# A change to a kernel

A Trainium2 kernel in raw Bass. Each change is traced through the code before it is run; then its result is given, and at the end why.

## The inputs

From the reference program:

~~~python
D_MODEL = 1024
BATCH = 1
SEQ = 1024
DEPTH = 1
DEC_BATCH = 8
DEC_SEQ = 16
PAST_LEN = 512
CHUNK = 64
SB_HEADS = 8
SB_HEAD_DIM = 64
SB_WIDTH = SB_HEADS * SB_HEAD_DIM
SB_Q_BLOCK = 128
HG_HEADS = 4
HG_KEY_DIM = 128
HG_VAL_DIM = 128
HG_KEY_WIDTH = HG_HEADS * HG_KEY_DIM
HG_VAL_WIDTH = HG_HEADS * HG_VAL_DIM
HG_BLOCK = 16
NORM_EPS = 1e-6
IN_SIZES = (SB_WIDTH, SB_WIDTH, SB_WIDTH, SB_WIDTH,
            HG_KEY_WIDTH, HG_KEY_WIDTH, HG_VAL_WIDTH, HG_VAL_WIDTH,
            D_MODEL, D_MODEL)
IN_WIDTH = sum(IN_SIZES)
kernel_name = 'stickbreak_hgrn2_streaming_step'
_drawn_inputs = setup_inputs
def setup_inputs(seed: int = 0) -> dict:
    key = jax.random.key(seed)
    ks = jax.random.split(key, 16)
    f32 = jnp.float32
    nrm = lambda k, shape: jax.random.normal(k, shape, f32)
    return {
        'x_prompt': nrm(ks[0], (BATCH, SEQ, D_MODEL)),
        'x_sample': nrm(ks[1], (DEC_BATCH, DEC_SEQ, D_MODEL)),
        'cache_sb_k': nrm(ks[2], (DEPTH, DEC_BATCH, PAST_LEN, SB_HEADS, SB_HEAD_DIM)),
        'cache_sb_v': nrm(ks[3], (DEPTH, DEC_BATCH, PAST_LEN, SB_HEADS, SB_HEAD_DIM)),
        'state_hgrn': 0.5 * nrm(ks[4], (DEPTH, DEC_BATCH, HG_HEADS, HG_KEY_DIM, HG_VAL_DIM)),
        'g_pre': 1.0 + 0.02 * nrm(ks[5], (DEPTH, D_MODEL)),
        'w_in': nrm(ks[6], (DEPTH, D_MODEL, IN_WIDTH)) * D_MODEL ** -0.5,
        'b_gate': 0.02 * nrm(ks[7], (DEPTH, 2 * D_MODEL)),
        'hg_lb_raw': 0.1 * nrm(ks[8], (DEPTH + 1, HG_KEY_WIDTH)),
        'hg_norm_g': 1.0 + 0.02 * nrm(ks[9], (DEPTH, HG_HEADS, HG_VAL_DIM)),
        'w_branch_a': nrm(ks[10], (DEPTH, SB_WIDTH, D_MODEL)) * SB_WIDTH ** -0.5,
        'w_branch_b': nrm(ks[11], (DEPTH, HG_VAL_WIDTH, D_MODEL)) * HG_VAL_WIDTH ** -0.5,
        'w_out': nrm(ks[12], (DEPTH, D_MODEL, D_MODEL)) * D_MODEL ** -0.5,
        'g_post': 1.0 + 0.02 * nrm(ks[13], (DEPTH, D_MODEL)),
    }
def setup_inputs(seed=0):
    import zlib
    import numpy as np
    out = dict(_drawn_inputs(seed))
    spreads = {}
    factors = {}
    for name, (base, spread) in spreads.items():
        noise = np.random.default_rng([zlib.crc32(name.encode()), seed]).standard_normal(out[name].shape)
        drawn = base * np.exp(spread * noise) if base else spread * noise
        out[name] = jnp.asarray(drawn.astype(out[name].dtype))
    for name, factor in factors.items():
        out[name] = (out[name] * factor).astype(out[name].dtype)
    return out
~~~

## The kernel

This version passes the check below. Parts that the changes do not touch are left out, as marked.

~~~python
from contextlib import ExitStack
import numpy as np
import concourse.bass as bass
from concourse import mybir
F32 = mybir.dt.float32
F32R = mybir.dt.float32r
ALU = mybir.AluOpType
ACT = mybir.ActivationFunctionType
P = 128
D = 1024
SEQ, STREAMS, DSEQ, PAST = 1024, 8, 16, 512
TOK = SEQ + STREAMS * DSEQ
WIN = 384
NW = TOK // WIN
KT_N = D // P
# ... lines 16 to 18 left out
NS = 24
PIECES = 3
EPS = 1e-6
BIG = 3.0e38
BLK = 32
NBLK = SEQ // BLK
NT = TOK // P
GATE_G0 = 4 * 2 * PAIRS
OUT_G0 = GATE_G0 + 3 * 8
# ... lines 28 to 46 left out
DIAGS = diagonals_until(NS - 1)
def sums_until(n):
    return sum(STEPS[i][1] > 0 for i in range(n + 1))
SUMS = sums_until(NS - 1)
def spread(weights, total):
    out, acc, done = [], 0.0, 0
    for w in weights:
        acc += w
        upto = int(round(total * acc / sum(weights)))
        out.append(list(range(done, upto)))
        done = upto
    return out
# ... lines 59 to 65 stand in the diff
for _dm in range(3, 8):
    MERGE += [("gate", _dm, 0), ("gate", _dm, 1), ("branch", _dm, 0)]
def gate_window_no(dm, kind, w):
    return 3 * GATE_G0 + 6 * dm + 3 * kind + w
def win_of(g):
    if g < GATE_G0:
        return 3 * g
    if g >= OUT_G0:
        return OUT_W0 + 3 * (g - OUT_G0)
    what, dm, kind = MERGE[g - GATE_G0]
    assert what == "gate"
    return gate_window_no(dm, kind, 0)
GATE_B_SLOT = (8, 7, 6, 8, 7, 8, 7, 8)
def slot_user_before(dm, kind):
# ... lines 80 to 85 stand in the diff
    return divmod(n, 3) if n < 18 else (6 + n % 2, (n - 18) // 2)
def tile_rank(n):
    wd, j, _ = STEPS[n]
    return 4 * wd + 3 - j
# ... lines 90 to 93 left out
SPLITS, SUM_SPLITS = rows_until(NS - 1), sum_rows_until(NS - 1)
SW = PAST + P
# ... lines 96 to 100 left out
def build(nc, xT, wch, ckT, cv, st, c1, c2, yT, okT, ov, osp, oss, spill):
    with ExitStack() as ctx:
# ... lines 103 to 124 left out
        xh, _ = take("xh", [P, KT_N, TOK], F32R)
# ... lines 126 to 137 left out
        stage, slots = [], {}
# ... lines 139 to 144 left out
        qT, kT, zA, v_nat, hq, kb, lf, i_nat, zB = stage
# ... lines 146 to 160 left out
        bm, _ = take("bm", [P, NBLK + STREAMS])
        be, _ = take("be", [P, NBLK + STREAMS])
        gg, _ = take("gg", [P, NBLK + STREAMS])
        em, _ = take("em", [P, STREAMS])
# ... lines 165 to 175 left out
        Es = place("Es", [P, 2, SW])
        CUs = place("CUs", [P, 2, SW])
        As = place("As", [P, 5, 256])
        EK = place("EK", [P, TOK])
        EQ = place("EQ", [P, TOK])
# ... lines 181 to 214 left out
        bank = [ctx.enter_context(nc.psum_tensor(f"bank{i}", [P, 512], F32)) for i in range(8)]
        CH, Z, OB, TB, XB = bank[0:2], bank[2:5], bank[5], bank[6], bank[7]
# ... lines 217 to 221 left out
        ident = cst(C1, k1, "ident")
        bgate, lbraw, hgn, gpre, gpost, eps_col = (cst(C1, k1, n) for n in ("bgate", "lbraw", "hgn", "gpre", "gpost", "eps"))
        negtri, negones, causal, hgmask, hgmask_s, smask, reset, reset_s, rows4, rows8 = (
# ... lines 225 to 248 left out
        s_lf = sem("forget_log")
# ... lines 250 to 283 left out
        s_cs = sem("sample_log_weights")
        s_as = sem("sample_weights")
        s_asm = sem("sample_weights_masked")
        s_ast = sem("sample_weights_turned")
        s_ate = sem("sample_weights_turned_in_sbuf")
# ... lines 289 to 292 left out
        s_scan = sem("decay_scanned")
        s_bmc = sem("block_ends_copied")
        s_A = sem("decay_centred")
        s_ge = sem("block_decay_log")
        s_EX = sem("decay_exp")
# ... lines 298 to 332 left out
        s_mg = sem("merged")
        s_mh = sem("merged_high")
        s_ml = sem("merged_low")
# ... lines 336 to 347 left out
        def need(eng, s, v):
            if v > 0:
                eng.wait_ge(s, v)
# ... lines 351 to 372 left out
        def _(sp):
# ... lines 374 to 395 left out
            for p in range(PAIRS):
# ... lines 397 to 401 left out
                else:
                    sp.wait_ge(s_xlo, NW * 4)
                    sp.wait_ge(s_xsa, NW * 3)
# ... lines 405 to 407 left out
                sp.wait_ge(s_qk, NS * (p + 1))
# ... lines 409 to 411 left out
                sp.dma_start(spill[p, :, 0:SEQ], zA[:, 0:SEQ]).then_inc(s_spA, 16)
# ... lines 413 to 416 left out
                sp.dma_start(spill[p, :, SEQ:TOK], zAs[:, :]).then_inc(s_spA, 16)
# ... lines 418 to 426 left out
                sp.wait_ge(s_ch, NBLK * (p + 1))
                sp.dma_start(osp[p], St[NBLK % 8][:, :]).then_inc(s_so, 16)
# ... lines 429 to 437 left out
            sp.wait_ge(s_spA, 32 * PAIRS)
            sp.wait_ge(s_spB, 16 * PAIRS)
            for t in range(3, 8):
# ... lines 441 to 447 stand in the diff
                    if lo < 6:
                        sp.wait_ge(s_yo, 2 * w + lo // 3 + 1)
                    else:
                        sp.wait_ge(s_yo3, w + 1)
                    r = slice(lo, hi)
                    sp.dma_start(yT[:, r, w * WIN:(w + 1) * WIN], yb[:, r, w * WIN:(w + 1) * WIN]).then_inc(s_out, 16)
            sp.wait_ge(s_out, 16 * 3 * NW)
# ... lines 455 to 459 left out
        def _(pe):
            def product(g, w, q, n=None):
                n = win_of(g) + w if n is None else n
# ... lines 463 to 467 left out
                for m in range(8 * q, 8 * q + 8):
                    k, part = m // 3, m % 3
                    if g == 0 and part == 0:
# ... lines 471 to 479 stand in the diff
                                         start=(m == 0), stop=(m == 23))
                    if m == 23:
                        i.then_inc(s_win, 1)
            def transpose_window(n, idx, src):
                pe.wait_ge(s_ev, n + 1)
                need(pe, s_te, idx)
                for t in range(3):
                    i = nc.tensor.transpose(TB[:, t * P:(t + 1) * P], src[:, t * P:(t + 1) * P], ident)
# ... lines 488 to 515 left out
            for p in range(PAIRS):
# ... lines 517 to 520 left out
                for n in range(B_STEPS):
# ... lines 522 to 536 left out
                    if 2 <= n <= NS + 1:
# ... lines 538 to 540 left out
                        def add(weights, rows, lo):
# ... lines 542 to 588 left out
                for m in range(A_STEPS):
                    if m == 0:
# ... lines 591 to 593 left out
                        for g in range(2):
                            own = qbd[:, 4 * g:4 * g + 4, :, :].rearrange("p i h t -> p (i h t)")
                            i = nc.tensor.matmul(Z[2][:, P * g:P * g + P], own, kTs[:, :], start=True, stop=True)
                        i.then_inc(s_zs, 1)
                        for g in range(2):
                            for r in range(4):
                                q = qbd[:, 4 * g + r, :, :].rearrange("p h t -> p (h t)")
                                i = nc.tensor.matmul(Z[g][32 * r:32 * r + 32, :], q, KT_[:, 4 * g + r, :], start=True, stop=True)
                            i.then_inc(s_zs, 1)
                    if m == 1:
# ... lines 604 to 611 stand in the diff
                        for g in range(2):
                            nc.tensor.matmul(OB[:, P * g:P * g + P], As[:, 4, P * g:P * g + P], vs[:, :], start=(g == 0), stop=True,
                                             skip_group_check=True)
                        pe.wait_ge(s_kv[1], 16 * (p + 1))
                        for j in (3, 2, 1, 0):
                            for n in range(STREAMS):
                                g, r = divmod(n, 4)
                                i = nc.tensor.matmul(OB[32 * r:32 * r + 32, P * g:P * g + P], As[:, j, 32 * n:32 * n + 32],
                                                     V_[:, n, j, :], start=False, stop=True, skip_group_check=True)
                        i.then_inc(s_os, 1)
                    if m == 3:
                        pe.wait_ge(s_oso, p + 1)
                        for g in range(2):
                            i = nc.tensor.transpose(OB[:, 2 * P + P * g:2 * P + P * g + P], Os[:, P * g:P * g + P], ident)
                        i.then_inc(s_ost, 1)
                    if m >= 3:
                        c = m - 3
                        pieces, mid = A_PIECES[m], len(A_PIECES[m]) // 2
# ... lines 630 to 633 left out
                        if c < NT:
# ... lines 635 to 639 left out
                            nc.tensor.transpose(XB[:, 0:P], lf[:, c * P:(c + 1) * P], ident).then_inc(s_kt, 1)
# ... lines 641 to 647 left out
                        if 1 <= c <= NT:
# ... lines 649 to 653 left out
                            if b < 8:
                                if b >= 2:
                                    pe.wait_ge(s_ch, NBLK * p + 4 * (b - 1))
                                updates = ((Z[b % 2], b % 2),)
                            else:
                                pe.wait_ge(s_ch, NBLK * (p + 1))
# ... lines 660 to 669 left out
                        if 2 <= c <= NT + 1:
# ... lines 671 to 680 left out
                            if b < 8:
                                for s in range(4):
                                    nb = 4 * b + s
                                    if nb:
                                        pe.wait_ge(s_ch, NBLK * p + nb)
# ... lines 686 to 714 left out
            for g in range(GATE_G0 + 4, OUT_G0):
# ... lines 716 to 725 left out
                for w in range(NW):
# ... lines 727 to 729 left out
                    for half, bk in ((0, UA[n % 2]), (1, UB[n % 2])):
                        for m in range(12):
                            t, part = 4 * half + m // 3, m % 3
# ... lines 733 to 761 left out
        def _(act):
# ... lines 763 to 783 left out
            def window_attention(pp, w12):
                c, w = prologue_window(w12) if pp == 0 else divmod(w12, 3)
                n = win_of(8 * pp if pp else 0) + w12
                cols = slice(w * WIN, (w + 1) * WIN)
# ... lines 788 to 813 left out
            def window_recurrence(p, w12):
                c, w = divmod(w12, 3)
                n = win_of(4 + 8 * p) + w12
                cols = slice(w * WIN, (w + 1) * WIN)
# ... lines 818 to 838 left out
            def window_gate(dm, kind, w):
# ... lines 840 to 849 left out
                nc.scalar.activation(s, s, ACT.Exp, scale=-1.0).then_inc(s_sig, 1)
            def gate_slot_free(dm, kind):
                if dm < 2:
                    act.wait_ge(s_qk, NS * PAIRS)
                    act.wait_ge(s_av, NS * PAIRS)
# ... lines 855 to 862 left out
            def gated_high(t):
                act.wait_ge(s_gr[t], 16)
                nc.scalar.activation(gh[:, ROW_OF[t], :], graw[:, ROW_OF[t], :], ACT.Copy).then_inc(s_gh, 1)
# ... lines 866 to 878 left out
            nc.scalar.activation(lbv[:, 1:3, :], lbv[:, 1:3, :], ACT.Exp).then_inc(s_lbe, 1)
            act.wait_ge(s_lb, 6)
            nc.scalar.activation(lbv[:, 4, :], lbv[:, 4, :], ACT.Ln).then_inc(s_lbe, 1)
            for w in range(NW):
                act.wait_ge(s_xms, w + 1)
                need(act, s_xn, KT_N * w)
                nc.scalar.activation(xrs[:, :], Z[w][:, 0:WIN], ACT.Ln, scale=-1.0 / D, bias=eps_col).then_inc(s_xln, 1)
                act.wait_ge(s_xln, w + 1)
                nc.scalar.activation(xrs[:, :], xrs[:, :], ACT.Exp, scale=-0.5).then_inc(s_xrs, 1)
# ... lines 888 to 890 left out
                for r in range(4):
                    act.wait_ge(s_xn, KT_N * w + 2 * r + 2)
                    nc.scalar.activation(xh[:, 2 * r:2 * r + 2, w * WIN:(w + 1) * WIN], xw[w][:, 2 * r:2 * r + 2, :],
                                         ACT.Copy).then_inc(s_xhi, 1)
# ... lines 895 to 907 left out
            for p in range(PAIRS):
                recurrence_over(act, p - 1, norm=False)
                late = []
                for n in range(B_STEPS):
                    if n < NS:
# ... lines 913 to 916 left out
                        nc.scalar.activation(E[n % 3][:, c0:QW], Z[n % 3][:, c0:QW], ACT.Exp).then_inc(s_E, 1)
                        act.wait_ge(s_E, t + 1)
                        nc.scalar.activation(E[n % 3][:, c0:QW], E[n % 3][:, c0:QW], ACT.Ln, bias=1.0).then_inc(s_L, 1)
                    if 2 <= n <= NS + 1:
# ... lines 921 to 926 left out
                        nc.scalar.activation(Aw[m % 2][:, c0:QW], Z[m % 3][:, c0:QW], ACT.Exp).then_inc(s_a, 1)
# ... lines 928 to 935 left out
                for m in range(A_STEPS):
                    if m == 0:
                        parts = [(Es[:, :, PAST:SW], Z[2][:, 0:256].rearrange("r (g c) -> r g c", g=2))]
                        parts += [(Es[:, g, 0:PAST], Z[g][:, :]) for g in range(2)]
                        for r, (e, z) in enumerate(parts):
                            act.wait_ge(s_zs, 3 * p + r + 1)
# ... lines 942 to 961 stand in the diff
                            act.wait_ge(s_kt, NT * p + c + 1)
                            need(act, s_KV, NT * p + c - 1 if c >= 2 else 0)
                            nc.scalar.activation(kendH[c % 2][:, :], XB[:, 0:P], ACT.Copy).then_inc(s_kn, 1)
                        for g in range(3):
                            if c == MS_STEP[g]:
# ... lines 967 to 969 left out
                                nc.scalar.activation(HRS[g][:, 0:n], XB[:, 0:n], ACT.Ln, scale=-1.0 / P, bias=eps_col).then_inc(s_hl, 1)
                                act.wait_ge(s_hl, 3 * p + g + 1)
                                nc.scalar.activation(HRS[g][:, 0:n], HRS[g][:, 0:n], ACT.Exp, scale=-0.5).then_inc(s_hr, 1)
                        if c in OUT_STEP:
                            g = OUT_STEP.index(c)
# ... lines 975 to 977 left out
                            nc.scalar.activation(OC[g][:, 0:n], OB[:, 0:n], ACT.Copy).then_inc(s_oc, 1)
# ... lines 979 to 988 left out
                    if p == PAIRS - 1 and m in RELOAD_STEPS:
                        gated_high(RELOAD_STEPS.index(m))
            for kind in range(2):
                for w in range(NW):
# ... lines 993 to 999 left out
                        gated_high(t)
            for dm in range(3, 8):
                for kind in range(2):
# ... lines 1003 to 1015 stand in the diff
                act.wait_ge(s_yl, w + 1)
                nc.scalar.activation(yrs[w][:, :], yrs[w][:, :], ACT.Exp, scale=-0.5).then_inc(s_yr, 1)
            act.wait_ge(s_u, 24)
            for n in range(3 * KT_N):
# ... lines 1020 to 1024 left out
                nc.scalar.activation(yb[:, k, w * WIN:(w + 1) * WIN], CH[n % 2][:, 0:WIN], ACT.Copy,
                                     scale=gpost[:, k:k + 1]).then_inc(s_ev, 1)
# ... lines 1027 to 1030 left out
        def _(dve):
            V = nc.vector
            def split_weights(g):
# ... lines 1034 to 1037 left out
                V.tensor_tensor(wl[g % 3][:, :, :], wr[g % 3][:, :, :], wh[g % 2][:, :, :].bitcast(F32),
                                ALU.subtract).then_inc(s_wlo, 1)
# ... lines 1040 to 1048 left out
            def low_parts(pp, what):
                dve.wait_ge(s_qkh, 6 * pp + (2, 6)[what])
                if what == 0:
                    for h in range(2):
                        own, other = slice(DH * h, DH * h + DH), slice(DH * (1 - h), DH * (1 - h) + DH)
                        V.tensor_tensor(KS[h][other, :], kT[own, 0:SEQ], KS[h][own, :].bitcast(F32), ALU.subtract).then_inc(s_qkl, 1)
# ... lines 1055 to 1057 left out
                for n, (h, dst) in enumerate(((1, 1), (1, 0), (0, 1), (0, 0))):
                    own, to = slice(DH * h, DH * h + DH), slice(DH * dst, DH * dst + DH)
                    if n >= 2:
                        dve.wait_ge(s_qkl, 6 * pp + 2 + n)
                    V.tensor_tensor(QL[h][to, :], qT[own, 0:SEQ], QS[h][own, :].bitcast(F32), ALU.subtract).then_inc(s_qkl, 1)
            def turn_attention(pp, w12):
                c, w = divmod(w12, 3)
                if c == 2:
                    turned(6 * pp + w, v_nat[:, w * WIN:(w + 1) * WIN], ((s_av, NS * pp), (s_vout, 16 * pp), (s_cp, 5 * pp)))
            def window_recurrence(p, w12):
                c, w = divmod(w12, 3)
                if w == 0:
                    split_weights(4 + 8 * p + c + 1)
            def turn_recurrence(p, w12):
# ... lines 1072 to 1077 stand in the diff
                for b in range(blocks):
                    i = V.scalar_tensor_tensor(imaskL[:, b0 + b, :], i_nat[:, c * P:(c + 1) * P], rows[:, b:b + 1],
                                               imaskH[:, b0 + b, :].bitcast(F32), ALU.mult, ALU.subtract)
                i.then_inc(s_iml, 1)
            def gated_low(t):
                dve.wait_ge(s_gh, t + 1)
                r = graw[:, ROW_OF[t], :]
                V.tensor_tensor(gl[:, ROW_OF[t], :], r, gh[:, ROW_OF[t], :].bitcast(F32), ALU.subtract).then_inc(s_gl, 1)
            for r in range(1, 4):
                dve.wait_ge(s_xsq, r + 1)
                need(dve, s_xsa, r - 1)
                V.tensor_tensor(xsa[0][:, :, :], xsa[0][:, :, :], xsq[r % 2][:, :, :], ALU.add).then_inc(s_xsa, 1)
            dve.wait_ge(s_c, 32)
            V.memset(qbd[:, :, :, :], 0.0).then_inc(s_qz, 1)
            V.tensor_scalar(ngate[:, :], bgate, -1.0, None, ALU.mult)
            V.tensor_tensor(lbv[:, 0, :], lbraw[:, 0:4], lbraw[:, 4:8], ALU.max).then_inc(s_lb, 1)
            dve.wait_ge(s_lb, 1)
            for r in range(2):
                V.tensor_tensor(lbv[:, 1 + r, :], lbraw[:, 4 * r:4 * r + 4], lbv[:, 0, :], ALU.subtract).then_inc(s_lb, 1)
            dve.wait_ge(s_lbe, 1)
            V.tensor_tensor(lbv[:, 3, :], lbv[:, 1, :], lbv[:, 2, :], ALU.add).then_inc(s_lb, 1)
# ... lines 1099 to 1101 left out
            V.tensor_tensor(lbv[:, 4, :], lbv[:, 2, :], lbv[:, 3, :], ALU.mult).then_inc(s_lb, 1)
# ... lines 1103 to 1106 left out
            V.tensor_copy(smask, OB[:, 0:256]).then_inc(s_cr, 1)
            for w in range(NW):
                def low(r):
                    dve.wait_ge(s_xhi, 4 * w + r + 1)
                    t, cols = slice(2 * r, 2 * r + 2), slice(w * WIN, (w + 1) * WIN)
                    V.tensor_tensor(xl[:, t, cols], xw[w][:, t, :], xh[:, t, cols].bitcast(F32), ALU.subtract).then_inc(s_xlo, 1)
                dve.wait_ge(s_xrs, w + 1)
                for k in range(KT_N):
                    V.scalar_tensor_tensor(xw[w][:, k, :], xw[w][:, k, :], gpre[:, k:k + 1], xrs[:, 0:WIN],
                                           ALU.mult, ALU.mult).then_inc(s_xn, 1)
# ... lines 1117 to 1129 left out
            for p in range(PAIRS):
                recurrence_over(dve, p - 1, norm=False)
                late = []
                for n in range(B_STEPS):
                    if n < NS:
# ... lines 1135 to 1138 left out
                        if diagonal(n):
                            i.then_inc(s_sp1, 1)
                            dve.wait_ge(s_sp1, DIAGS * p + diagonals_until(n))
                            V.tensor_tensor(e[:, c0:c0 + P], e[:, c0:c0 + P], causal, ALU.mult).then_inc(s_sp, 1)
                        else:
                            i.then_inc(s_sp, 1)
                        if q > 0:
# ... lines 1146 to 1149 left out
                            V.tensor_tensor(SPL[n % 2][:, c0:QW], e[:, c0:QW], SPH[n % 2][:, c0:QW].bitcast(F32),
                                            ALU.subtract).then_inc(s_spl, 1)
                        if q > 1:
# ... lines 1153 to 1156 left out
                            V.tensor_tensor(SUL[h][:, cs:QW], SUM[h][:, cs:QW], SUH[h][:, cs:QW].bitcast(F32),
                                            ALU.subtract).then_inc(s_Sl, 1)
                    if n >= 3:
                        wd, j, h = STEPS[n - 3]
                        if j == 0 and h == 1:
                            dve.wait_ge(s_silu, 6 * p + 3)
                            dve.wait_ge(s_av, NS * p + n - 2)
                            for g in range(2):
                                r = slice(DH * g, DH * g + DH)
                                i = V.tensor_tensor(zA[r, wd * QW:(wd + 1) * QW], OH[g][r, :], zA[r, wd * QW:(wd + 1) * QW],
                                                    ALU.mult)
                            i.then_inc(s_gA, 1)
                    if n == 12:
# ... lines 1170 to 1175 left out
                        dve.wait_ge(s_qz, 1)
                        for h in range(2):
                            r = slice(DH * h, DH * h + DH)
                            V.tensor_copy(qbd[r, :, h, :], qT[r, SEQ:TOK].rearrange("d (i t) -> d i t", t=DSEQ)).then_inc(s_cp, 1)
# ... lines 1180 to 1185 stand in the diff
                    for w12 in late:
                        window_recurrence(p, w12)
                for w12 in late:
                    turn_recurrence(p, w12)
                attention_over(dve, p)
# ... lines 1191 to 1201 stand in the diff
                        V.scalar_tensor_tensor(own, own, 88.0, Z[2][:, 0:256].rearrange("r (g c) -> r g c", g=2),
                                               ALU.min, ALU.max).then_inc(s_sps, 1)
                        dve.wait_ge(s_sps, 3 * p + 1)
                        V.tensor_tensor(own, own, smask.rearrange("r (g c) -> r g c", g=2), ALU.mult).then_inc(s_spm, 1)
                        for g in range(2):
                            e = Es[:, g, 0:PAST]
                            dve.wait_ge(s_Ls, 3 * p + g + 2)
                            V.scalar_tensor_tensor(e, e, 88.0, Z[g][:, :], ALU.min, ALU.max).then_inc(s_sps, 1)
                            dve.wait_ge(s_sps, 3 * p + g + 2)
# ... lines 1211 to 1241 stand in the diff
                        V.tensor_tensor(lf[:, 0:SEQ].rearrange("c (n t) -> c n t", t=BLK), kb[:, 0:SEQ].rearrange("c (n t) -> c n t", t=BLK),
                                        gg[:, 0:NBLK, None].broadcast_to([P, NBLK, BLK]), ALU.mult).then_inc(s_hke, 1)
                        V.tensor_tensor(lf[:, SEQ:TOK].rearrange("c (n t) -> c n t", t=DSEQ), kb[:, SEQ:TOK].rearrange("c (n t) -> c n t", t=DSEQ),
                                        gg[:, NBLK:, None].broadcast_to([P, STREAMS, DSEQ]), ALU.mult).then_inc(s_hke, 1)
                    if m == 2:
# ... lines 1247 to 1249 left out
                        V.tensor_tensor(S0s[:, :, :], S0s[:, :, :], em[:, :, None].broadcast_to([P, STREAMS, P]), ALU.mult).then_inc(s_S0m, 1)
                    if m == 3:
                        dve.wait_ge(s_ost, p + 1)
                        dve.wait_ge(s_cp, 5 * (p + 1))
                        ob = OB[:, 256:512].rearrange("d (i h t) -> d i h t", h=2, t=DSEQ)
                        for h in range(2):
                            r = slice(DH * h, DH * h + DH)
                            z = zAs[r, :].rearrange("d (i t) -> d i t", t=DSEQ)
                            V.tensor_tensor(z, ob[r, :, h, :], z, ALU.mult).then_inc(s_gs, 1)
                    if m >= 3:
                        c = m - 3
                        if c < NT:
# ... lines 1262 to 1264 left out
                            V.scalar_tensor_tensor(attm[c % 3][:, :], Z[2][:, 0:P], BIG, hgmask if c < 8 else hgmask_s,
                                                   ALU.min, ALU.mult).then_inc(s_atm, 1)
# ... lines 1267 to 1269 left out
                            V.tensor_tensor(kendL[c % 2][:, :], XB[:, 0:P], kendH[c % 2][:, :].bitcast(F32),
                                            ALU.subtract).then_inc(s_knl, 1)
                            if c < 8:
                                values_low(p, c)
                        if 1 <= c <= 8:
# ... lines 1275 to 1278 left out
                            for s in range(4):
# ... lines 1280 to 1283 left out
                                V.scalar_tensor_tensor(St[(n + 1) % 8][:, :], St[n % 8][:, :], gg[:, n:n + 1],
                                                       Z[b % 2][:, s * P:(s + 1) * P], ALU.mult, ALU.add).then_inc(s_ch, 1)
                        if c == NT + 1:
                            dve.wait_ge(s_h3, NT * (p + 1))
                            V.tensor_tensor(S0s[:, :, :], S0s[:, :, :], gg[:, NBLK:, None].broadcast_to([P, STREAMS, P]),
                                            ALU.mult).then_inc(s_ss1, 1)
                            dve.wait_ge(s_ss1, p + 1)
                            dve.wait_ge(s_KV, NT * (p + 1))
                            for half in range(2):
                                s = S0s[:, 4 * half:4 * half + 4, :].rearrange("c i v -> c (i v)")
                                V.tensor_tensor(s, Z[half][:, :], s, ALU.add).then_inc(s_ss, 1)
                        if c == 8:
                            values_low(p, c)
                        if c in MS_STEP:
# ... lines 1298 to 1301 left out
                            V.tensor_tensor(OC[g][:, 0:n], OC[g][:, 0:n], HRS[g][:, 0:n], ALU.mult).then_inc(s_hg1, 1)
                            dve.wait_ge(s_hg1, 3 * p + g + 1)
                            dve.wait_ge(s_silu, 6 * p + 6)
                            V.scalar_tensor_tensor(zB[:, t0 * P:t1 * P], OC[g][:, 0:n], hgn[:, p:p + 1], zB[:, t0 * P:t1 * P],
                                                   ALU.mult, ALU.mult).then_inc(s_hg, 1)
                    if p + 1 < PAIRS and m in STACK_STEPS[1:]:
                        low_parts(p + 1, STACK_STEPS.index(m) - 1)
                    if p + 1 < PAIRS:
                        for w12 in late:
                            turn_attention(p + 1, w12)
                        late = ended(A_PIECES[m])
                        for w12 in late:
                            window_attention(p + 1, w12)
                    else:
                        for w12 in ended(A_PIECES[m]):
                            if w12 % 3 == 0:
                                split_weights(32 + w12 // 3 + 1)
                        if m in RELOAD_STEPS:
                            gated_low(RELOAD_STEPS.index(m))
# ... lines 1321 to 1323 left out
            def products(dm, w):
                n = 3 * dm + w
                cols = slice(w * WIN, (w + 1) * WIN)
                dve.wait_ge(s_u, n + 1)
                dve.wait_ge(s_sig, 6 * dm + 3 + w + 1)
# ... lines 1329 to 1354 stand in the diff
                split_weights(OUT_G0 + k + 1)
            for w in range(NW):
                y, x = yb[:, 0:6, w * WIN:(w + 1) * WIN], xres[:, 0:6, w * WIN:(w + 1) * WIN]
                dve.wait_ge(s_yr, w + 1)
                dve.wait_ge(s_ev, OUT_W0 + 20 + 2 * w)
                for lo, hi in ((0, 3), (3, 6)):
                    V.tensor_tensor(y[:, lo:hi, :], y[:, lo:hi, :], yrs[w][:, None, :].broadcast_to([P, hi - lo, WIN]),
                                    ALU.mult).then_inc(s_yg, 1)
# ... lines 1363 to 1365 left out
                    V.tensor_tensor(y[:, lo:hi, :], y[:, lo:hi, :], x[:, lo:hi, :], ALU.add).then_inc(s_yo, 1)
        @block.gpsimd
        def _(pool):
            G = nc.gpsimd
            def silu_product(n, idx, half, z):
                pool.wait_ge(s_sg, half + 1)
                pool.wait_ge(s_ev, n + 1)
                G.tensor_tensor(z, z, tmpT[idx % 2][:, :], ALU.mult).then_inc(s_silu, 1)
# ... lines 1374 to 1381 left out
            for m in range(3, 3 * NW):
# ... lines 1383 to 1385 left out
                G.tensor_tensor(xsa[w % 2][:, :, :], xsa[w % 2][:, :, :], xsq[(3 * w + r) % 2][:, :, :], ALU.add).then_inc(s_xsa, 1)
            for w12 in range(12):
                window_attention(0, w12)
            for p in range(PAIRS):
                def later_sum(n):
# ... lines 1391 to 1406 left out
                    G.tensor_tensor(dst[:, lo:QW], dst[:, lo:QW], src[:, lo:QW], ALU.add).then_inc(s_S, 1)
                recurrence_over(pool, p - 1, norm=False)
                for n in range(B_STEPS):
                    if 2 <= n <= NS + 1 and diagonal(n - 2):
                        m = n - 2
                        c0 = first_col(m)
                        pool.wait_ge(s_a, NS * p + m + 1)
                        G.tensor_tensor(Aw[m % 2][:, c0:c0 + P], Aw[m % 2][:, c0:c0 + P], causal, ALU.mult).then_inc(s_am, 1)
# ... lines 1415 to 1421 left out
                for m in range(A_STEPS):
                    if m == 1:
                        pool.wait_ge(s_EX, 4 * (p + 1))
                        G.tensor_tensor(hq[:, :], hq[:, :], EQ[:, :], ALU.mult).then_inc(s_hqd, 1)
                    if 2 <= m < NT + 2:
# ... lines 1427 to 1434 left out
                        G.tensor_tensor(imaskH[:, b0:b0 + blocks, :],
                                        i_nat[:, None, c * P:(c + 1) * P].broadcast_to([P, blocks, P]),
                                        rows[:, :, None].broadcast_to([P, blocks, P]), ALU.mult).then_inc(s_im, 1)
# ... lines 1438 to 1440 left out
            for dm in range(8):
                for w in range(NW):
                    cols = slice(w * WIN, (w + 1) * WIN)
                    pool.wait_ge(s_mb, 3 * dm + w + 1)
                    pool.wait_ge(s_ma, 3 * dm + w + 1)
                    G.tensor_tensor(slots[dm][:, cols], slots[dm][:, cols], slots[GATE_B_SLOT[dm]][:, cols], ALU.add).then_inc(s_mg, 1)
            def add_square(k, w):
                pool.wait_ge(s_yq, (3 * k + w if k < 6 else 18 + 2 * w) + 1)
                need(pool, s_ya, 3 * (k - 2) + w + 1)
                G.tensor_tensor(ysa[w][:, :], ysa[w][:, :], ysq[w][:, :], ALU.add).then_inc(s_ya, 1)
            def finish(w):
# ... lines 1452 to 1454 left out
                G.tensor_tensor(y, y, yrs[w][:, None, :].broadcast_to([P, 2, WIN]), ALU.mult).then_inc(s_yg3, 1)
# ... lines 1456 to 1485 left out
def chunk_weights(w_in, wa, wb, w_out):
    def cols(m, c):
# ... lines 1488 to 1504 left out
    out.extend(cols(branches, dm) for dm in range(3))
    for dm in range(3, 8):
        gates(dm)
        out.append(cols(branches, dm))
    out.extend(cols(w_out, n) for n in range(8))
# ... lines 1510 to 1550 left out
~~~

## The check

Each version is built for the chip and then run in the instruction-level simulator with its race detector on. The run must end, and the outputs must be finite and agree with the reference within bounds. A version can fail by a data race, a semaphore race, a deadlock, NaN or inf, wrong values, a read of memory that it has not written, or a refusal by the build. The simulator fills memory that was never written with NaN and refuses most reads of bytes that still belong to an earlier tile. The race detector takes semaphore waits and drains, with what follows from them, as order. Queue order serves between TensorE's matmuls and transposes, except in the row-tile case below; on another engine it does not order a compute instruction's write after an earlier compute instruction's read, whatever the distance. It also counts as data races, when nothing orders them, two engines on one PSUM bank and 32-partition quadrant, reads included; two matmuls from different row tiles of one tiling mode into one bank and quadrant; and two Pool instructions in which different Q7 cores both read or both write the same 16 partitions, the cores being counted from each operand's start partition. A wait on an engine's compute instruction covers its earlier compute instructions. Most reads of SBUF or PSUM bytes last written under another tensor's name are refused, padding included.

## Change 1, to the kernel above

~~~diff
--- before.py
+++ after.py
@@ -59,7 +59,7 @@
 B_STEPS = NS + 3
 B_PIECES = spread([700 if n < 2 else max(QW - first_col(n), 300) if n < NS else 400 for n in range(B_STEPS)], 12 * PIECES)
 A_STEPS = 3 + NT + 3
-A_PIECES = spread([5, 4, 4] + [2] * (A_STEPS - 3), 12 * PIECES)
+A_PIECES = spread([7, 3, 3] + [2] * (A_STEPS - 3), 12 * PIECES)
 def ended(pieces):
     return [x // PIECES for x in pieces if x % PIECES == PIECES - 1]
 MERGE = [("gate", dm, kind) for dm in range(3) for kind in range(2)] + [("branch", dm, 0) for dm in range(3)]
@@ -80,6 +80,8 @@
     slot = dm if kind == 0 else GATE_B_SLOT[dm]
     return max([d for d in range(dm) if GATE_B_SLOT[d] == slot], default=-1)
 ROW_OF = (4, 5, 6, 3, 0, 1, 2, 7)
+MERGED = [(dm, 0) for dm in range(7)] + [(dm, 1) for dm in range(7)] + [(7, 0)]
+MERGED += [(dm, 2) for dm in range(7)] + [(7, 1), (7, 2)]
 def prologue_window(i):
     return (i % 2, i // 2) if i < 6 else (i // 3, i % 3)
 def output_product(n):
@@ -441,7 +443,7 @@
                 sp.dma_start(graw[:, ROW_OF[t], :], spill[t]).then_inc(s_gr[t], 16)
             for g in range(39, 64):
                 load_chunk(g)
-            sp.wait_ge(s_ml, 10)
+            sp.wait_ge(s_ml, len(MERGED))
             sp.dma_start(xres[:, :, :], xT).then_inc(s_xr, 16)
             for w in range(NW):
                 for lo, hi in ((0, 3), (3, 6), (6, 8)):
@@ -471,9 +473,9 @@
                         pe.wait_ge(s_xhi, 4 * w + k // 2 + 1)
                     if g == 0 and part == 1:
                         pe.wait_ge(s_xlo, 4 * w + k // 2 + 1)
-                    if g == OUT_G0 and part == 0 and (w == 0 or k == 7):
-                        pe.wait_ge(s_mh, k + 1 + w)
-                        pe.wait_ge(s_ml, k + 1 + w)
+                    if g == OUT_G0 and part == 0:
+                        pe.wait_ge(s_mh, MERGED.index((k, w)) + 1)
+                        pe.wait_ge(s_ml, MERGED.index((k, w)) + 1)
                     weights = wl[g % 3] if part == 2 else wh[g % 2]
                     rows = xl if part == 1 else xh
                     i = nc.tensor.matmul(CH[n % 2][:, 0:WIN], weights[:, k, :], rows[:, k, w * WIN:(w + 1) * WIN],
@@ -604,8 +606,11 @@
                         for g in range(2):
                             pe.wait_ge(s_asm, 2 * p + g + 1)
                             for j in range(4):
-                                nc.tensor.transpose(Z[g][:, P * j:P * j + P], Es[:, g, P * j:P * j + P], ident)
-                            nc.tensor.transpose(Z[2][:, P * g:P * g + P], Es[:, g, PAST:SW], ident).then_inc(s_ast, 1)
+                                i = nc.tensor.transpose(Z[g][:, P * j:P * j + P], Es[:, g, P * j:P * j + P], ident)
+                            i.then_inc(s_ast, 1)
+                        for g in range(2):
+                            i = nc.tensor.transpose(Z[2][:, P * g:P * g + P], Es[:, g, PAST:SW], ident)
+                        i.then_inc(s_ast, 1)
                     if m == 2:
                         pe.wait_ge(s_gA, 2 * (p + 1))
                         pe.wait_ge(s_ate, p + 1)
@@ -942,20 +947,21 @@
                             nc.scalar.activation(e, z, ACT.Exp).then_inc(s_Es, 1)
                             act.wait_ge(s_Es, 3 * p + r + 1)
                             nc.scalar.activation(e, e, ACT.Ln, bias=1.0).then_inc(s_Ls, 1)
-                    if m == 1:
-                        for g in range(2):
-                            act.wait_ge(s_cs, 2 * p + g + 1)
-                            nc.scalar.activation(Es[:, g, :], CUs[:, g, :], ACT.Exp).then_inc(s_as, 1)
-                        for g in range(2):
-                            act.wait_ge(s_ast, 2 * p + g + 1)
-                            nc.scalar.activation(As[:, 0:4, P * g:P * g + P], Z[g][:, :].rearrange("s (j c) -> s j c", j=4), ACT.Copy)
-                        nc.scalar.activation(As[:, 4, :], Z[2][:, 0:256], ACT.Copy).then_inc(s_ate, 1)
                         act.wait_ge(s_ge, 2 * (p + 1))
                         nc.scalar.activation(gg[:, :], be[:, :], ACT.Exp).then_inc(s_EX, 1)
                         nc.scalar.activation(em[:, :], bm[:, NBLK:], ACT.Exp).then_inc(s_EX, 1)
                         act.wait_ge(s_A, 2 * (p + 1))
                         nc.scalar.activation(EK[:, :], lf[:, :], ACT.Exp, scale=-1.0).then_inc(s_EX, 1)
                         nc.scalar.activation(EQ[:, :], lf[:, :], ACT.Exp).then_inc(s_EX, 1)
+                    if m == 1:
+                        for g in range(2):
+                            act.wait_ge(s_cs, 2 * p + g + 1)
+                            nc.scalar.activation(Es[:, g, :], CUs[:, g, :], ACT.Exp).then_inc(s_as, 1)
+                        for g in range(2):
+                            act.wait_ge(s_ast, 3 * p + g + 1)
+                            nc.scalar.activation(As[:, 0:4, P * g:P * g + P], Z[g][:, :].rearrange("s (j c) -> s j c", j=4), ACT.Copy)
+                        act.wait_ge(s_ast, 3 * p + 3)
+                        nc.scalar.activation(As[:, 4, :], Z[2][:, 0:256], ACT.Copy).then_inc(s_ate, 1)
                     if m >= 3:
                         c = m - 3
                         if c < NT:
@@ -1003,13 +1009,10 @@
                     for w in range(NW):
                         window_gate(dm, kind, w)
             act.wait_ge(s_win, OUT_W0)
-            for dm in range(7):
-                act.wait_ge(s_mg, 3 * dm + 3)
-                nc.scalar.activation(xh[:, dm, :], slots[dm][:, :], ACT.Copy).then_inc(s_mh, 1)
-            for w in range(NW):
+            for dm, w in MERGED:
                 cols = slice(w * WIN, (w + 1) * WIN)
-                act.wait_ge(s_mg, 21 + w + 1)
-                nc.scalar.activation(xh[:, 7, cols], slots[7][:, cols], ACT.Copy).then_inc(s_mh, 1)
+                act.wait_ge(s_mg, 3 * dm + w + 1)
+                nc.scalar.activation(xh[:, dm, cols], slots[dm][:, cols], ACT.Copy).then_inc(s_mh, 1)
             def y_rstd(w):
                 act.wait_ge(s_yn, w + 1)
                 nc.scalar.activation(yrs[w][:, :], Z[w][:, 0:WIN], ACT.Ln, scale=-1.0 / D, bias=eps_col).then_inc(s_yl, 1)
@@ -1072,6 +1075,10 @@
                 c, w = divmod(w12, 3)
                 if c == 2:
                     turned(6 * p + 3 + w, i_nat[:, w * WIN:(w + 1) * WIN], ((s_h3, NT * p), (s_im, NT * p)))
+            def own_weights(p, g):
+                dve.wait_ge(s_as, 2 * p + g + 1)
+                V.scalar_tensor_tensor(Es[:, g, PAST:SW], Es[:, g, PAST:SW], BIG, smask[:, P * g:P * g + P],
+                                       ALU.min, ALU.mult).then_inc(s_asm, 1)
             def values_low(p, c):
                 dve.wait_ge(s_im, NT * p + c + 1)
                 blocks, rows, b0 = (4, rows4, 4 * (c % 2)) if c < 8 else (8, rows8, 0)
@@ -1180,6 +1187,27 @@
                         V.tensor_copy(kTs[:, :], kT[:, SEQ:TOK]).then_inc(s_cp, 1)
                         V.tensor_copy(vs[:, :], v_nat[:, SEQ:TOK]).then_inc(s_cp, 1)
                         V.tensor_copy(zAs[:, :], zA[:, SEQ:TOK]).then_inc(s_cp, 1)
+                    if NS - 9 <= n < NS:
+                        c = n - (NS - 9)
+                        cols = slice(c * P, (c + 1) * P)
+                        dve.wait_ge(s_lf, 3 * (p + 1))
+                        V.tensor_tensor_scan(lf[:, cols], reset if c < 8 else reset_s, lf[:, cols], 0.0,
+                                             ALU.mult, ALU.add).then_inc(s_scan, 1)
+                    if n == NS:
+                        need(dve, s_EX, 4 * p)
+                        dve.wait_ge(s_scan, NT * (p + 1))
+                        bp = lf[:, 0:SEQ].rearrange("c (n t) -> c n t", t=BLK)
+                        bs = lf[:, SEQ:TOK].rearrange("c (n t) -> c n t", t=DSEQ)
+                        V.tensor_copy(bm[:, 0:NBLK], bp[:, :, BLK // 2 - 1]).then_inc(s_bmc, 1)
+                        V.tensor_copy(bm[:, NBLK:], bs[:, :, DSEQ // 2 - 1]).then_inc(s_bmc, 1)
+                        V.tensor_copy(be[:, 0:NBLK], bp[:, :, BLK - 1]).then_inc(s_bmc, 1)
+                        V.tensor_copy(be[:, NBLK:], bs[:, :, DSEQ - 1]).then_inc(s_bmc, 1)
+                        dve.wait_ge(s_bmc, 4 * (p + 1))
+                        V.tensor_tensor(bp, bp, bm[:, 0:NBLK, None].broadcast_to([P, NBLK, BLK]), ALU.subtract).then_inc(s_A, 1)
+                        V.tensor_tensor(bs, bs, bm[:, NBLK:, None].broadcast_to([P, STREAMS, DSEQ]), ALU.subtract).then_inc(s_A, 1)
+                        V.tensor_tensor(be[:, :], be[:, :], bm[:, :], ALU.subtract).then_inc(s_ge, 1)
+                        dve.wait_ge(s_ge, 2 * p + 1)
+                        V.tensor_tensor(be[:, 0:NBLK - 1], be[:, 0:NBLK - 1], bm[:, 1:NBLK], ALU.add).then_inc(s_ge, 1)
                     for w12 in late:
                         turn_recurrence(p, w12)
                     late = ended(B_PIECES[n])
@@ -1191,11 +1219,6 @@
                 late = []
                 for m in range(A_STEPS):
                     if m == 0:
-                        dve.wait_ge(s_lf, 3 * (p + 1))
-                        for c in range(NT):
-                            cols = slice(c * P, (c + 1) * P)
-                            V.tensor_tensor_scan(lf[:, cols], reset if c < 8 else reset_s, lf[:, cols], 0.0,
-                                                 ALU.mult, ALU.add).then_inc(s_scan, 1)
                         dve.wait_ge(s_Ls, 3 * p + 1)
                         dve.wait_ge(s_cr, 3)
                         own = Es[:, :, PAST:SW]
@@ -1211,31 +1234,17 @@
                             dve.wait_ge(s_spm, p + 1)
                             V.tensor_tensor_scan(CUs[:, g, ::-1], reset[:, 1:2].broadcast_to([P, SW]), Es[:, g, ::-1], 0.0,
                                                  ALU.mult, ALU.add).then_inc(s_scu, 1)
+                            if g == 1:
+                                own_weights(p, 0)
                             dve.wait_ge(s_scu, 2 * p + g + 1)
                             V.tensor_tensor(CUs[:, g, 0:PAST], Z[g][:, :], CUs[:, g, 0:PAST], ALU.subtract)
                             V.tensor_tensor(CUs[:, g, PAST:SW], Z[2][:, P * g:P * g + P], CUs[:, g, PAST:SW],
                                             ALU.subtract).then_inc(s_cs, 1)
-                        dve.wait_ge(s_scan, NT * (p + 1))
-                        bp = lf[:, 0:SEQ].rearrange("c (n t) -> c n t", t=BLK)
-                        bs = lf[:, SEQ:TOK].rearrange("c (n t) -> c n t", t=DSEQ)
-                        V.tensor_copy(bm[:, 0:NBLK], bp[:, :, BLK // 2 - 1]).then_inc(s_bmc, 1)
-                        V.tensor_copy(bm[:, NBLK:], bs[:, :, DSEQ // 2 - 1]).then_inc(s_bmc, 1)
-                        V.tensor_copy(be[:, 0:NBLK], bp[:, :, BLK - 1]).then_inc(s_bmc, 1)
-                        V.tensor_copy(be[:, NBLK:], bs[:, :, DSEQ - 1]).then_inc(s_bmc, 1)
-                        dve.wait_ge(s_bmc, 4 * (p + 1))
-                        V.tensor_tensor(bp, bp, bm[:, 0:NBLK, None].broadcast_to([P, NBLK, BLK]), ALU.subtract).then_inc(s_A, 1)
-                        V.tensor_tensor(bs, bs, bm[:, NBLK:, None].broadcast_to([P, STREAMS, DSEQ]), ALU.subtract).then_inc(s_A, 1)
-                        V.tensor_tensor(be[:, :], be[:, :], bm[:, :], ALU.subtract).then_inc(s_ge, 1)
-                        dve.wait_ge(s_ge, 2 * p + 1)
-                        V.tensor_tensor(be[:, 0:NBLK - 1], be[:, 0:NBLK - 1], bm[:, 1:NBLK], ALU.add).then_inc(s_ge, 1)
+                        own_weights(p, 1)
                         dve.wait_ge(s_zs, 3 * (p + 1))
                         need(dve, s_so, 16 * p)
                         V.memset(St[0][:, :], 0.0).then_inc(s_S0, 1)
                     if m == 1:
-                        for g in range(2):
-                            dve.wait_ge(s_as, 2 * p + g + 1)
-                            V.scalar_tensor_tensor(Es[:, g, PAST:SW], Es[:, g, PAST:SW], BIG, smask[:, P * g:P * g + P],
-                                                   ALU.min, ALU.mult).then_inc(s_asm, 1)
                         dve.wait_ge(s_EX, 4 * (p + 1))
                         V.tensor_tensor(kb[:, :], kb[:, :], EK[:, :], ALU.mult).then_inc(s_hki, 1)
                         dve.wait_ge(s_hki, p + 1)
@@ -1329,26 +1338,27 @@
                 a, b = slots[dm][:, cols], slots[GATE_B_SLOT[dm]][:, cols]
                 V.tensor_tensor(a, UA[n % 2][:, 0:WIN], a, ALU.mult).then_inc(s_ma, 1)
                 V.tensor_tensor(b, UB[n % 2][:, 0:WIN], b, ALU.mult).then_inc(s_mb, 1)
-            def merged_low(dm, cols=slice(0, TOK), n=None):
-                dve.wait_ge(s_mh, dm + 1 if n is None else n)
+            def merged_low(dm, w):
+                cols = slice(w * WIN, (w + 1) * WIN)
+                dve.wait_ge(s_mh, MERGED.index((dm, w)) + 1)
                 V.tensor_tensor(xl[:, dm, cols], slots[dm][:, cols], xh[:, dm, cols].bitcast(F32), ALU.subtract).then_inc(s_ml, 1)
             for g in range(GATE_G0 + 4, OUT_G0):
                 what, dm, kind = MERGE[g - GATE_G0]
                 for w in range(NW):
                     if what == "branch":
                         if dm == 7:
-                            for d in ((0, 1), (2,), (3, 4))[w]:
-                                merged_low(d)
+                            for d in range(7):
+                                merged_low(d, w)
                         products(dm, w)
+                        if dm == 7 and w == 1:
+                            merged_low(7, 0)
                     if w == 0:
                         split_weights(g + 1)
                     if dm == 2 and what == "gate":
                         for t in ((3, 4), (5,), (6,), (7,), (), ())[3 * kind + w]:
                             gated_low(t)
-            merged_low(5)
-            merged_low(6)
-            for w in range(NW):
-                merged_low(7, slice(w * WIN, (w + 1) * WIN), 8 + w)
+            merged_low(7, 1)
+            merged_low(7, 2)
             dve.wait_ge(s_u, 24)
             V.memset(no4[:, :], -1.0).then_inc(s_no, 1)
             for k in range(KT_N - 1):
~~~

### Trace

1. Hunks in order.
- `A_PIECES`: weights [5,4,4] become [7,3,3]; affects which windows end at m = 0 and 1.
- `MERGED`: new list of (dm, w).
- SP: the `xres` load waits `s_ml` for `len(MERGED)`, not 10.
- PE output: the `s_mh`/`s_ml` waits are by `MERGED.index((k, w)) + 1`.
- PE m == 1: the Z[2] transposes come after both Z[g] sets; `s_ast` rises 3 per pair.
- ACT: the `gg`, `em`, `EK`, `EQ` exps move from m == 1 to m == 0; `s_ast` waits are 3p+...
- ACT merge: 24 copies into `xh`, one per (dm, w).
- DVE `own_weights`: the `s_asm` multiply becomes a function, called within m == 0.
- DVE B loop: `lf` scans at n = 15..23, centring of `lf`, `bm`, `be` at n = 24; removed from m == 0.
- DVE merge: `merged_low(dm, w)` in `MERGED` order.

2. `A_PIECES`. A_STEPS = 15; both weight lists sum to 37 and spread 36 pieces. New running totals: 36·7/37 = 6.8→7, 36·10/37 = 9.7→10, 12.6→13. Old: 5, 9, 13. From 13 on they are equal. So windows 0 and 1 end at m = 0, window 2 at m = 1 (piece 8), window 3 at m = 2 (piece 11). Only window 1 changes step. DVE acts on window 1 not at all in `split_weights` (w == 0 only) and `turn_attention` acts only at c == 2.

3. Does PE now block at m = 0? Piece 6 starts window 2 in `CH[n % 2]`, the bank of window 0, so window 0 must be evacuated first. DVE handles `ended(A_PIECES[m])` within the same m. The ACT lines for this (979 to 988) are left out. If ACT did it in the same m, it waits at m = 0 for `s_zs`, which PE raises first, and for `s_ge`, `s_A`, which DVE raises at n = 24. No cycle shows there. A deferral past ACT's m = 1 waits would be a cycle, but no printed line shows one.

4. Scans in the B loop. `NS - 9 <= n < NS` gives n = 15..23 and c = 0..8, nine scans, so `s_scan` still reaches NT per pair. They wait `s_lf` at 3(p+1). Which windows write `lf`? The recurrence chunks follow q, f, i, gate, as `c == 2` with `i_nat` agrees; f is c = 1, windows 3 to 5, last piece 17. With QW = 512 and two wide blocks in order, the weights total 12080; the sum through n = 13 is 5760 (17 pieces) and through n = 14 is 6272 (19). Piece 17 thus runs at n = 14, just before the first wait at n = 15.

5. Can that wait close a cycle? At n = 15 DVE has already issued its softplus and split work for step 15. ACT's step-14 or step-15 work needs DVE results of earlier steps, and its exp of step 17 works on tile 15, whose DVE inputs precede the scan wait. So ACT can reach the window's log even if deferred a step. Weights for chunk 1 were split when window 0 ended. The ACT body that writes `lf` is left out; `lbv[:, 4, :]`, a log, fits kb first and `lf` last. Nothing printed but these scans reads raw `lf` after `s_lf`.

6. The n == NS block. `need(dve, s_EX, 4 * p)` makes the previous pair's ACT reads of `bm`, `be`, `lf` complete before `bm`/`be` are rewritten. `s_scan` at 9(p+1), then four copies, `s_bmc` at 4(p+1) before the in-place subtracts, `s_ge` at 2p+1 before the second `be` write. These are the same waits as in the removed block, and the removed block's `s_lf` wait moved along. All names are already written before being read.

7. ACT exps at m == 0. Does `gg` get overwritten under a reader? Its readers are DVE's `St` steps, `kend` and `S0s` of pair p-1, all ahead of the DVE `s_ge` increments of pair p; the wait at 2(p+1) covers them. `em` likewise. `EK` and `EQ` are overlay buffers: `Es` of the same family is written earlier in the same m. ACT has waited `s_zs`, raised by PE after the whole attention loop, and `s_A`, raised by DVE after its last step with n < NS. PE's completion also covers the tiles that Pool prepared for it. DVE step 26 touches `OH` and `zA`, and PE's `s_gA` wait before it writes `OB` fits `OH` being PSUM. The previous pair's Pool read of `EQ` produced `hq`, consumed by PE long before. `place`'s body is left out, so an overlap between `EK` and `CUs` cannot be excluded by its text, though five consecutive placements suggest none.

8. `own_weights`. DVE g = 0 raises `s_cs` to 2p+1. At g = 1 it does its softplus and scan, then `own_weights(p, 0)` waits `s_as` 2p+1. ACT at m == 1 waits only `s_cs` 2p+1, having finished m = 0 (its `s_Ls` work needs only PE; its windows need PE pieces). So ACT answers. ACT's write of `Es[:, 0, :]` follows the DVE scan that read it, through `s_scu` then `s_cs`. Then g = 1 raises `s_cs` 2p+2, ACT exps, and `own_weights(p, 1)` runs. No cycle.

9. PSUM at PE m == 1. After `s_asm` 2p+1 PE writes Z[0], whose last DVE read was the g = 0 subtract, ordered by `s_cs`→`s_as`→`s_asm`. DVE may still read Z[1] and Z[2]; would PE hit Z[2]? The Z[2] transposes now follow the `s_asm` 2p+2 wait, after the g = 1 subtract. The Trainium skill's PSUM page makes one bank and quadrant the unit of collision, and no shared bank is left. `s_ast` goes 3p+1, 3p+2, 3p+3 for Z[0], Z[1], Z[2]; ACT waits exactly these before each copy. While ACT reads Z[0], PE writes other banks.

10. Merge order. `MERGED` has 7 + 7 + 1 + 7 + 2 = 24 entries. ACT waits `s_mg` 3dm+w+1: (0,0) 1, (6,0) 19, (6,1) 20, (7,0) 22, (6,2) 21, (7,2) 24. DVE at branch 7: w = 0 does seven (d,0) lows, needing products through (6,0); then products(7,0). w = 1: seven (d,1), products(7,1), then (7,0), index 14, needing `s_mg` 22, already possible. w = 2: seven (d,2) needing 21, products(7,2), then (7,1), (7,2). DVE's order equals `MERGED`, so `s_ml` counts match, and no low waits on a later product.

11. `act.wait_ge(s_win, OUT_W0)`: all gate windows precede branch 7 in `MERGE`, so PE does not need branch 7 to reach it; `xh` and `xl` are then free.

12. PE output: (7,0) waits 15, (0,1) waits 8, (7,1) 23, (7,2) 24. The `xl` used at part 1 is covered at part 0 of the same k. Are overlays of `slots` exposed earlier, since w = 0 now needs only 15 lows? ACT's `yb` writes follow its last `xh` copy, which needs `s_mg` 24, hence products(7,2) and every earlier DVE low; only (7,1) and (7,2) remain, as when the wait was `s_ml` 8. `xres` waits for all 24.

13. No wait or bank is left open by the printed lines. The riskiest new access is PE's early write of Z[0] with DVE still in m == 0; `pe.wait_ge(s_asm, 2 * p + g + 1)` with the Z[2] transposes moved last closes it. Residual risk lies in the left-out ACT window handling and overlays. The forecast is a pass.

Verdict before the run: it passes the check (chance of passing: 84 in 100).

### Result

The version passed the check. It also gave the right result on a Trainium2 chip.

## Why change 1 passed

A near version failed with a data race:

~~~text
PsumBankConflict: PSUM bank conflict (core 0): PE WRITE(bank4) and the earlier DVE READ(bank4) both use PSUM bank 4, partitions 0-31, and nothing orders them: the earlier instruction is DVE instruction #229 and engine PE is only synchronized with DVE instructions through #227.
Prior Instruction I-11062 : DVE TensorTensor out=[dt.float32@CUs_119_set+1152:[[1280, 128], [1, 128]]] in=[dt.float32@bank4_set+128:[[512, 128], [1, 128]], dt.float32@CUs_119_set+1152:[[1280, 128], [1, 128]]] op=AluOpType.subtract  update:S[sample_log_weights]++1
[cut]
~~~

From that version to this one:

~~~diff
--- before.py
+++ after.py
@@ -607,6 +607,9 @@
                             pe.wait_ge(s_asm, 2 * p + g + 1)
                             for j in range(4):
-                                nc.tensor.transpose(Z[g][:, P * j:P * j + P], Es[:, g, P * j:P * j + P], ident)
-                            nc.tensor.transpose(Z[2][:, P * g:P * g + P], Es[:, g, PAST:SW], ident).then_inc(s_ast, 1)
+                                i = nc.tensor.transpose(Z[g][:, P * j:P * j + P], Es[:, g, P * j:P * j + P], ident)
+                            i.then_inc(s_ast, 1)
+                        for g in range(2):
+                            i = nc.tensor.transpose(Z[2][:, P * g:P * g + P], Es[:, g, PAST:SW], ident)
+                        i.then_inc(s_ast, 1)
                     if m == 2:
                         pe.wait_ge(s_gA, 2 * (p + 1))
@@ -956,6 +959,7 @@
                             nc.scalar.activation(Es[:, g, :], CUs[:, g, :], ACT.Exp).then_inc(s_as, 1)
                         for g in range(2):
-                            act.wait_ge(s_ast, 2 * p + g + 1)
+                            act.wait_ge(s_ast, 3 * p + g + 1)
                             nc.scalar.activation(As[:, 0:4, P * g:P * g + P], Z[g][:, :].rearrange("s (j c) -> s j c", j=4), ACT.Copy)
+                        act.wait_ge(s_ast, 3 * p + 3)
                         nc.scalar.activation(As[:, 4, :], Z[2][:, 0:256], ACT.Copy).then_inc(s_ate, 1)
                     if m >= 3:
~~~

The easiest break is PE's reuse of PSUM at `m == 1`. `own_weights(p, 0)` now raises `s_asm` to 2p+1 before DVE's `g == 1` subtracts, so that count no longer covers the read of `Z[2][:, P * g:P * g + P]`. `Z[2]` is `bank[4]`.

The near version transposed into `Z[2]` inside the `g` loop, likely its first-half transpose. The named DVE read takes bank4 from offset 128 and updates `sample_log_weights`: the `g == 1` subtract, #229. PE was ordered only through #227, which by queue order is likely `own_weights(p, 0)`. Disjoint columns do not help: the PSUM page makes bank × quadrant the unit.

Here both `Z[2]` transposes follow the second `pe.wait_ge(s_asm, 2 * p + g + 1)`, count 2p+2, raised after #229's place in the DVE queue. The early writes reach only `Z[0]`, whose reads precede 2p+1. `s_ast` becomes three per pair, and ACT waits 3p+1, 3p+2, 3p+3 before its three copies. In the kernel before the change, both mask multiplies sat at DVE's `m == 1`, after all subtracts, so 2p+1 covered both reads.

The rule comes from the PSUM page and the message.

The trace in hindsight. The forecast was right. Step 9 decided it: it asked whether PE would hit `Z[2]` under DVE's `g == 1` read and closed it with the 2p+2 wait. No step that the verdict rests on is false; step 6's "same waits" leaves out that `need(dve, s_EX, 4 * p)` is new, since the removed block has no such wait. The recount agrees: weights totalling 37 giving 7, 10, 13; 12080 with 17 and 19 pieces; 24 `MERGED` entries with waits 8, 15, 23 and 24.

Step 2 rested on DVE's left-out `window_attention`, step 3 on the left-out ACT window lines, steps 4 and 5 on the left-out step order and `lf` writer, step 7 on the body of `place`. The pass settles that none of these broke in the run.

To carry over. When a semaphore increment moves ahead of later work on its engine, list what the old count covered by queue order, and recheck every waiter for PSUM banks that the later work still reads, whole bank and not columns.
